# A change to a kernel

A Trainium2 kernel in Tile. Each change is traced through the code before it is run; then its result is given, and at the end why.

## The inputs

From the reference program:

~~~python
D_MODEL = 2048
BATCH = 1
SEQ = 512
DEPTH = 2
N_MIXERS = 2
NORM_EPS = 1e-6
GLA_HEADS = 4
GLA_QK = D_MODEL // 2
GLA_V = D_MODEL
GLA_DK = GLA_QK // GLA_HEADS
GLA_DV = GLA_V // GLA_HEADS
GLA_GATE_RANK = 16
GLA_GATE_TAU = 16.0
GLA_CHUNK = 64
GLA_IN = 2 * GLA_QK + 2 * GLA_V + GLA_GATE_RANK
MLA_HEADS = 16
MLA_Q_RANK = 512
MLA_KV_RANK = 512
MLA_NOPE = 128
MLA_ROPE = 64
MLA_V = 128
MLA_WIDTH = MLA_HEADS * MLA_V
MLA_IN = MLA_Q_RANK + MLA_KV_RANK + MLA_ROPE + MLA_WIDTH
ROPE_THETA = 10000.0
Q_BLOCK = 128
kernel_name = "hybrid_gla_mla_sandwich"
_drawn_inputs = setup_inputs
def setup_inputs(seed: int = 0) -> dict:
    key = jax.random.key(seed)
    ks = jax.random.split(key, 16)
    def w(k, shape):
        return jax.random.normal(k, shape, jnp.float32) * (shape[0] ** -0.5)
    def gain(k, n):
        return 1.0 + 0.05 * jax.random.normal(k, (n,), jnp.float32)
    x = jax.random.normal(ks[0], (BATCH, SEQ, D_MODEL), jnp.float32)
    positions = jnp.broadcast_to(jnp.arange(SEQ, dtype=jnp.int32)[None, :], (BATCH, SEQ))
    return {
        "x": x,
        "positions": positions,
        "l0_pre_norm": gain(ks[1], D_MODEL),
        "l0_gla_w_in": w(ks[2], (D_MODEL, GLA_IN)),
        "l0_gla_w_gk2": w(ks[3], (GLA_GATE_RANK, GLA_QK)),
        "l0_gla_b_gk": 0.1 * jax.random.normal(ks[4], (GLA_QK,), jnp.float32),
        "l0_gla_g_onorm": gain(ks[5], GLA_DV),
        "l0_gla_w_out": w(ks[6], (GLA_V, D_MODEL)),
        "l0_post_norm": gain(ks[7], D_MODEL),
        "l1_pre_norm": gain(ks[8], D_MODEL),
        "l1_mla_w_in": w(ks[9], (D_MODEL, MLA_IN)),
        "l1_mla_g_qa": gain(ks[10], MLA_Q_RANK),
        "l1_mla_w_qb": w(ks[11], (MLA_Q_RANK, MLA_HEADS * (MLA_NOPE + MLA_ROPE))),
        "l1_mla_g_kva": gain(ks[12], MLA_KV_RANK),
        "l1_mla_w_kvb": w(ks[13], (MLA_KV_RANK, MLA_HEADS * (MLA_NOPE + MLA_V))),
        "l1_mla_w_out": w(ks[14], (MLA_WIDTH, D_MODEL)),
        "l1_post_norm": gain(ks[15], D_MODEL),
    }
def setup_inputs(seed=0):
    import zlib
    import numpy as np
    out = dict(_drawn_inputs(seed))
    spreads = {}
    factors = {}
    for name, (base, spread) in spreads.items():
        noise = np.random.default_rng([zlib.crc32(name.encode()), seed]).standard_normal(out[name].shape)
        drawn = base * np.exp(spread * noise) if base else spread * noise
        out[name] = __import__('jax').numpy.asarray(drawn.astype(out[name].dtype))
    for name, factor in factors.items():
        out[name] = (out[name] * factor).astype(out[name].dtype)
    return out
~~~

## The kernel

This version passes the check below. Parts that the changes do not touch are left out, as marked.

~~~python
import math
import numpy as np
import concourse.bass as bass
from concourse import mybir
DT = mybir.dt
F32 = DT.float32
FR = DT.float32r
I32 = DT.int32
U8 = DT.uint8
BF16 = DT.bfloat16
AF = mybir.ActivationFunctionType
ALU = mybir.AluOpType
AX = mybir.AxisListType
P = 128
S = 512
D = 2048
ST = S // P
KT = D // P
EPS = 1e-6
GH = 4
GDK = 256
GDV = 512
GCH = 64
NCH = S // GCH
GRANK = 16
TAU = 16.0
MH = 16
NOPE = 128
ROPE = 64
# ... lines 30 to 32 left out
GQ0, GK0, GV0, GG0, GL0 = 0, 1024, 2048, 4096, 6144
# ... lines 34 to 36 left out
LN_EXP_SET = 6
MAGIC = 1.5 * 2.0 ** 23
def _parts(value, bits):
    out, rest = [], value
    for b in bits:
        e = math.floor(math.log2(abs(rest))) - b + 1
        part = math.floor(rest / 2.0 ** e) * 2.0 ** e
        out.append(part)
        rest -= part
    out.append(float(np.float32(rest)))
    return out
class Trunk:
    def __init__(self, tc, a):
        self.tc, self.nc, self.a = tc, tc.nc, a
    def slot(self, tag, shape, dtype, name):
        return self.sl.tile(shape, dtype, tag=tag, name=name)
    def tmp(self, shape, dtype, name):
        return self.sl.tile(shape, dtype, tag="tmp", name=name, bufs=6)
# ... lines 55 to 60 stand in the diff
        o = 0
        for c0, n in segs:
            nc.sync.dma_start(
# ... lines 64 to 71 stand in the diff
    def mm3(self, out, lh, ll, rh, rl, start, stop):
        t = self.nc.tensor
        t.matmul(out, lh, rh, start=start, stop=False)
        t.matmul(out, ll, rh, start=False, stop=False)
        t.matmul(out, lh, rl, start=False, stop=stop)
    def block_t(self, w, segs, hi, lo, nk, evac):
        nt = sum(n for _, n in segs) // P
        ps = [self.acc(f"acc{t}") for t in range(nt)]
        for k0 in range(0, nk, 2):
            wh, wl = self.chunk(w, k0, 2, segs)
            for t in range(nt):
                c = slice(t * P, (t + 1) * P)
                for kk in range(2):
                    k = k0 + kk
                    self.mm3(ps[t], wh[:, kk, c], wl[:, kk, c], hi[:, k, :], lo[:, k, :],
# ... lines 87 to 120 stand in the diff
    def total(self, parts, name):
        t = self.st.tile([P, 1], F32, tag="ssq", name=name, bufs=4)
        self.nc.vector.tensor_reduce(t, parts, axis=AX.X, op=ALU.add)
        return t
    def build(self):
        tc, a = self.tc, self.a
        from contextlib import ExitStack
        with ExitStack() as ctx:
            pool = lambda name, **k: ctx.enter_context(tc.tile_pool(name=name, **k))
            self.cp = pool("const", bufs=1)
            self.st = pool("stat", bufs=1)
            self.wp = pool("w", bufs=1)
            self.sl = pool("slots", bufs=1)
            self.dr = pool("dr", bufs=1, space=bass.MemoryType.DRAM)
            self.psm = pool("ps_mm", bufs=4, space=bass.MemoryType.PSUM)
            self.pss = pool("ps_sc", bufs=2, space=bass.MemoryType.PSUM)
            self.pst = pool("ps_t", bufs=2, space=bass.MemoryType.PSUM)
# ... lines 138 to 144 stand in the diff
                                lambda k: (self.act_hi[:, k, :], self.act_lo[:, k, :]),
                                self.between)
# ... lines 147 to 196 stand in the diff
        k = self.tmp([P, P], F32, "k")
        v.tensor_copy(ang, posi)
        v.tensor_scalar(ang, ang, invf, None, ALU.mult)
        for mult, bits in ((4096.0, (7, 7, 7, 7)), (1.0, (11, 11))):
            v.tensor_scalar(k, ang, 1.0 / (2.0 * math.pi * mult), MAGIC, ALU.mult, ALU.add)
            v.tensor_scalar(k, k, MAGIC, None, ALU.subtract)
            for part in _parts(2.0 * math.pi * mult, bits):
                v.scalar_tensor_tensor(ang, k, -part, ang, ALU.mult, ALU.add)
        lim = float(np.nextafter(np.float32(math.pi), np.float32(0)))
        sn = self.tmp([P, P], F32, "sn")
        v.tensor_scalar(sn, ang, lim, -lim, ALU.min, ALU.max)
        cs = self.tmp([P, P], F32, "cs")
        v.scalar_tensor_tensor(cs, sn, -1.0, sn, ALU.mult, ALU.max)
        v.tensor_scalar(cs, cs, -1.0, math.pi / 2, ALU.mult, ALU.add)
# ... lines 211 to 218 stand in the diff
        for i, t in enumerate((cs, nsn, sn)):
            nc.gpsimd.dma_start(self.trigd[i].rearrange("b f n -> (b f) n"), t)
    def rows_to_act(self, s, xrow, rstd, gains):
        nc = self.nc
        cols = slice(s * P, (s + 1) * P)
        for g in range(4):
            xn = self.tmp([P, 512], F32, "xn")
            nc.vector.scalar_tensor_tensor(xn, xrow[:, g * 512:(g + 1) * 512], rstd, gains[g],
                                           ALU.mult, ALU.mult)
            pt = self.pst.tile([P, 512], F32, tag="pt", name="xn_t")
            for j in range(4):
                nc.tensor.transpose(pt[:, j * P:(j + 1) * P], xn[:, j * P:(j + 1) * P], self.ident)
# ... lines 231 to 258 stand in the diff
            self.qk_block(h)
            if h:
                ps = [self.acc(f"v_acc{s}") for s in range(ST)]
                self.v_begin()
                self.block_s(w, GV0 + h * GDV, 512, 0, ps, hi, lo, KT, evac=self.v_evac)
            else:
                self.gate_block(h)
            self.scores(h)
            if h + 1 < GH:
                self.decays(h + 1)
            self.values(h)
        for h in range(GH):
            for vt in range(4):
                k = h * 4 + vt
                nc.scalar.copy(hi[:, k, :], self.sg[h][:, vt, :])
                nc.vector.tensor_tensor(lo[:, k, :], self.sg[h][:, vt, :],
                                        hi[:, k, :].bitcast(F32), ALU.subtract)
    def v_begin(self):
        self.vh = [self.slot(f"b{s}", [P, GDV], FR, f"v_hi{s}") for s in range(ST)]
        self.vl = [self.slot(f"b{4 + s}", [P, GDV], FR, f"v_lo{s}") for s in range(ST)]
# ... lines 279 to 316 stand in the diff
            nc.scalar.activation(t, t, AF.Ln, bias=1.0)
            b = self.tmp([P, S], F32, "b")
# ... lines 319 to 363 stand in the diff
        nc = self.nc
        g = self.tmp([P, 512], F32, "gate")
        nc.vector.tensor_scalar(g, ps, -85.0, None, ALU.max)
        nc.scalar.activation(out, g, AF.Exp, scale=-1.0)
        nc.scalar.activation(out, out, AF.Ln, bias=1.0)
        nc.scalar.activation(out, out, AF.Exp, scale=-1.0)
        nc.vector.tensor_tensor(out, out, g, ALU.mult)
    def gate_block(self, h):
        self.sg[h] = self.slot(f"g{h}", [P, 4, S], F32, f"sg{h}")
        self.block_t(self.a["l0_gla_w_in"], [(GG0 + h * GDV, GDV)], self.act_hi, self.act_lo, KT,
# ... lines 374 to 388 stand in the diff
        pa = self.pss.tile([P, 512], F32, tag="sc", name="a_diag")
# ... lines 390 to 419 stand in the diff
        nc, v, te = self.nc, self.nc.vector, self.nc.tensor
        at = lambda t, j: (t[0], t[1], t[2][:, 0:256], t[2][:, 256:384])[j]
        sg = self.sg[h]
        ssq = self.tmp([P, S], F32, "o_ssq")
        for vt in range(4):
            c = slice(vt * P, (vt + 1) * P)
            po = self.pst.tile([P, 512], F32, tag="pt", name="o_t")
            for j in range(ST):
                self.mm3(po[:, j * P:], self.vh[j][:, c], self.vl[j][:, c], at(self.at_h, j),
                         at(self.at_l, j), j == 0, j == ST - 1)
            if vt == 0:
                nc.scalar.activation(ssq, po, AF.Square)
            else:
                sq = self.tmp([P, S], F32, "o_sq")
                nc.scalar.activation(sq, po, AF.Square)
                v.tensor_tensor(ssq, ssq, sq, ALU.add)
            v.tensor_tensor(sg[:, vt, :], po, sg[:, vt, :], ALU.mult)
        pn = self.pst.tile([P, 512], F32, tag="pt", name="o_norm")
        te.matmul(pn, self.ones, ssq, start=True, stop=True)
        r = self.tmp([P, S], F32, "o_rstd")
        nc.scalar.activation(r, pn, AF.Ln, scale=1.0 / GDV, bias=self.eps)
        nc.scalar.activation(r, r, AF.Exp, scale=-0.5)
        for vt in range(4):
            g = self.gcol[:, R_GON + vt:R_GON + vt + 1]
            v.scalar_tensor_tensor(sg[:, vt, :], sg[:, vt, :], g, r, ALU.mult, ALU.mult)
    def out_proj(self, w, gpost, y_of, then):
# ... lines 446 to 451 left out
        hi, lo = Part(0), Part(1)
        gp = [self.gain_slots(f"b{16 + i}") for i in range(4)]
        for i in range(4):
            nc.gpsimd.dma_start(gp[i], gpost[None, i * 512:(i + 1) * 512].to_broadcast([P, 512]))
        self.yo = [None] * ST
        parts = [self.st.tile([P, 5], F32, tag=f"yparts{s}", name=f"yparts{s}") for s in range(ST)]
        def evac(i, c0, n, off):
            def f(s, ps):
                if self.yo[s] is None:
                    self.yo[s] = self.slot(f"g{s}", [P, D], F32, f"yo{s}")
                self.sumsq(ps[:, off:off + n], parts[s][:, i:i + 1])
                b = c0 // 512
                v.tensor_tensor(self.yo[s][:, c0:c0 + n], ps[:, off:off + n],
                                gp[b][:, c0 - b * 512:c0 - b * 512 + n], ALU.mult)
                if i == 4:
                    then(s, self.yo[s], self.rstd_of(self.total(parts[s], "y_ssq"), D, "y_rstd"))
            return f
        for i in range(3):
            ps = [self.acc(f"yo_acc{s}") for s in range(ST)]
            self.block_s(w, i * 512, 512, 0, ps, hi, lo, KT, evac=evac(i, i * 512, 512, 0))
        ps = [self.acc(f"yo_acc{s}") for s in range(ST)]
        self.block_s(w, 1536, 256, 0, ps, hi, lo, KT, evac=evac(3, 1536, 256, 0))
        self.block_s(w, 1792, 256, 256, ps, hi, lo, KT, evac=evac(4, 1792, 256, 256), resident=True)
    def gain_slots(self, tag):
        return self.slot(tag, [P, 512], F32, "gain")
    def between(self, s, yo, rstd):
        nc, v, a = self.nc, self.nc.vector, self.a
        if s == 0:
            self.gpre = [self.slot(f"b{20 + i}", [P, 512], F32, f"gpre{i}") for i in range(4)]
            for i in range(4):
                nc.gpsimd.dma_start(self.gpre[i],
                                    a["l1_pre_norm"][None, i * 512:(i + 1) * 512].to_broadcast([P, 512]))
        r = slice(s * P, (s + 1) * P)
        parts = self.st.tile([P, 4], F32, tag="parts", name="parts", bufs=2)
        for g in range(4):
            c = slice(g * 512, (g + 1) * 512)
            xo = self.slot(f"b{(s * 4 + g) % 8}", [P, 512], F32, "xo")
            nc.gpsimd.dma_start(xo, a["x"][0, r, c])
            v.scalar_tensor_tensor(yo[:, c], yo[:, c], rstd, xo, ALU.mult, ALU.add)
            self.sumsq(yo[:, c], parts[:, g:g + 1])
        nc.sync.dma_start(self.x1d[r, :], yo)
        r1 = self.rstd_of(self.total(parts, "x1_ssq"), D, "x1_rstd")
        self.rows_to_act(s, yo, r1, self.gpre)
    def finish(self, s, yo, rstd):
        nc, v, a = self.nc, self.nc.vector, self.a
        r = slice(s * P, (s + 1) * P)
        for g in range(4):
            c = slice(g * 512, (g + 1) * 512)
            xo = self.tmp([P, 512], F32, "xo")
            nc.gpsimd.dma_start(xo, self.x1d[r, c])
            v.scalar_tensor_tensor(yo[:, c], yo[:, c], rstd, xo, ALU.mult, ALU.add)
            nc.sync.dma_start(a["out"][0, r, c], yo[:, c])
    def mla(self):
        nc, a = self.nc, self.a
        w = a["l1_mla_w_in"]
        hi, lo = self.act_hi, self.act_lo
        cq = self.latent_begin(0, "cq")
        ps = [self.acc(f"cq_acc{s}") for s in range(ST)]
        self.block_s(w, MQ0, 256, 0, ps, hi, lo, KT, resident=True)
# ... lines 511 to 513 left out
        ps = [self.acc(f"ckv_acc{s}") for s in range(ST)]
        self.block_s(w, MKV0, 512, 0, ps, hi, lo, KT, evac=self.latent_evac)
# ... lines 516 to 530 left out
        for h in range(MH):
            if h < 1:
                th, tl = self.slot("b24", [P, S], FR, "y_hi"), self.slot("b25", [P, S], FR, "y_lo")
            elif h < 9:
                th = self.slot(f"b{2 * h - 2}", [P, S], FR, "y_hi")
                tl = self.slot(f"b{2 * h - 1}", [P, S], FR, "y_lo")
            elif h < 10:
                th, tl = self.slot("b22", [P, S], FR, "y_hi"), self.slot("b23", [P, S], FR, "y_lo")
            else:
                th, tl = hi[:, h - 10, :], lo[:, h - 10, :]
# ... lines 541 to 548 left out
    def latent_evac(self, s, ps):
        ssq = self.st.tile([P, 1], F32, tag="ssq", name="lat_ssq", bufs=4)
# ... lines 551 to 555 left out
    def latent_end(self, dst, row):
        nc = self.nc
        for k in range(RK):
            pt = self.pst.tile([P, 512], F32, tag="pt", name="lat_t")
# ... lines 560 to 566 left out
    def key_rope(self):
# ... lines 568 to 576 left out
        ps = self.acc("kr_acc")
        for c in range(2):
            raw = self.wp.tile([P, 8, ROPE], F32, tag="raw", name="kr_raw", bufs=3)
            nc.sync.dma_start(raw, a["l1_mla_w_in"][c * 8 * P:(c + 1) * 8 * P, MR0:MR0 + ROPE]
                              .rearrange("(k p) n -> p k n", p=P))
            wt = self.wp.tile([P, 8, 2 * ROPE], FR, tag="w_hi", name="kr_w", bufs=4)
# ... lines 583 to 608 left out
    def pair_chunk(self, w, c0, hd, cut, k0):
        nc = self.nc
        raw = self.wp.tile([P, 2, 2 * hd], F32, tag="raw", name="pw_raw", bufs=3)
# ... lines 612 to 616 left out
        hi = self.wp.tile([P, 2, 2 * hd], FR, tag="w_hi", name="pw_hi", bufs=4)
        lo = self.wp.tile([P, 2, 2 * hd], FR, tag="w_lo", name="pw_lo", bufs=4)
# ... lines 619 to 621 left out
    def project(self, p):
# ... lines 623 to 635 left out
        ps = [self.acc(f"q_acc{i}") for i in range(3)]
        ch = [self.pair_chunk(a["l1_mla_w_qb"], p * 2 * (NOPE + ROPE), NOPE + ROPE, NOPE, k0)
              for k0 in (0, 2)]
        for i in (2, 0, 1):
            c = slice(i * P, (i + 1) * P)
            for k in range(RK):
                wh, wl = ch[k // 2]
                self.mm3(ps[i], wh[:, k % 2, c], wl[:, k % 2, c], self.cq[0][k], self.cq[1][k],
# ... lines 644 to 646 left out
            else:
                sw = self.tmp([P, S], F32, "qr_sw")
                for g in range(4):
                    nc.scalar.copy(sw[32 * g:32 * g + 32], ps[i][32 * (g ^ 1):32 * (g ^ 1) + 32, :])
                t = self.tmp([P, S], F32, "qr_t")
                v.tensor_tensor(t, ps[i], self.cos, ALU.mult)
                v.tensor_tensor(sw, sw, self.sin, ALU.mult)
                v.tensor_tensor(t, t, sw, ALU.add)
                A, B = slice(0, ROPE), slice(ROPE, P)
                nc.scalar.copy(qr[0][A], t[A])
                v.tensor_tensor(qr[0][B], t[A], qr[0][A].bitcast(F32), ALU.subtract)
                nc.scalar.copy(qr[1][B], t[B])
                v.tensor_tensor(qr[1][A], t[B], qr[1][B].bitcast(F32), ALU.subtract)
        ch = [self.pair_chunk(a["l1_mla_w_kvb"], p * 4 * NOPE, 2 * NOPE, NOPE, k0) for k0 in (0, 2)]
        for i in range(2):
            pk = self.acc(f"k_acc{i}")
            c = slice(i * P, (i + 1) * P)
            for k in range(RK):
                wh, wl = ch[k // 2]
                self.mm3(pk, wh[:, k % 2, c], wl[:, k % 2, c], self.ckv[0][k], self.ckv[1][k],
                         k == 0, k == RK - 1)
            self.split_from(pk, *kn[i])
        for s2 in range(2):
            pv = self.acc(f"v_acc{s2}")
            for i in range(2):
                r = slice((s2 * 2 + i) * P, (s2 * 2 + i + 1) * P)
                for k in range(RK):
                    wh, wl = ch[k // 2]
                    self.mm3(pv[:, i * 256:(i + 1) * 256], self.ckv[0][k][:, r], self.ckv[1][k][:, r],
                             wh[:, k % 2, 256:512], wl[:, k % 2, 256:512], k == 0, k == RK - 1)
            self.split_from(pv, ah[:, b + 4 + s2, :], al[:, b + 4 + s2, :])
    def attend(self, p):
        nc, v, te = self.nc, self.nc.vector, self.nc.tensor
        qn, kn, vv, qr = self.pairs[p]
        for hh in range(2):
            h = 2 * p + hh
            probs = []
            for i in range(ST):
                n = (i + 1) * P
                r = slice(i * P, n)
                sc = self.pss.tile([P, 512], F32, tag="sc", name="sc")
                self.mm3(sc[:, 0:n], qn[hh][0][:, r], qn[hh][1][:, r], kn[hh][0][:, 0:n],
                         kn[hh][1][:, 0:n], True, False)
                te.matmul(sc[:, 0:n], qr[hh][:, r], self.krh[:, 0:n], start=False, stop=False)
                te.matmul(sc[:, 0:n], qr[hh][:, r], self.krl[:, 0:n], start=False, stop=True)
                v.copy_predicated(sc[:, r], self.m_future, self.big)
                m = self.st.tile([P, 1], F32, tag="mx", name="mx", bufs=4)
                v.tensor_reduce(m, sc[:, 0:n], axis=AX.X, op=ALU.max)
                nm = self.st.tile([P, 1], F32, tag="nmx", name="nmx", bufs=4)
                v.tensor_scalar(nm, m, -SCALE, None, ALU.mult)
                pr = self.tmp([P, S], F32, "pr")
                sm = self.st.tile([P, 1], F32, tag="sm", name="sm", bufs=4)
                nc.scalar.activation(pr[:, 0:n], sc[:, 0:n], AF.Exp, scale=SCALE, bias=nm, accum_out=sm)
                rs = self.st.tile([P, 1], F32, tag="rs", name="rs", bufs=4)
                v.reciprocal(rs, sm)
                v.tensor_scalar(pr[:, 0:n], pr[:, 0:n], rs, None, ALU.mult)
                probs.append(pr)
            th = [self.slot(f"b{16 + i}", [P, n], FR, f"pt_h{i}") for i, n in enumerate((512, 384, 384))]
            tl = [self.slot(f"b{19 + i}", [P, n], FR, f"pt_l{i}") for i, n in enumerate((512, 384, 384))]
            for g, js in enumerate(((0,), (1,), (2, 3))):
                pt = self.pst.tile([P, 512], F32, tag="pt", name="pt")
                o = 0
                for j in js:
                    for i in range(j, ST):
                        te.transpose(pt[:, o:o + P], probs[i][:, j * P:(j + 1) * P], self.ident)
                        o += P
                self.split_from(pt[:, 0:o], th[g], tl[g])
            at = lambda t, j: (t[0], t[1], t[2][:, 0:256], t[2][:, 256:384])[j]
            po = self.pst.tile([P, 512], F32, tag="pt", name="o_t")
            for j in range(ST):
                c = slice(hh * P, (hh + 1) * P)
                self.mm3(po[:, j * P:], vv[j][0][:, c], vv[j][1][:, c], at(th, j), at(tl, j),
                         j == 0, j == ST - 1)
            y = self.gates[h // 4][:, h % 4, :]
            v.tensor_tensor(y, po, y, ALU.mult)
_INS = ["x", "positions", "l0_pre_norm", "l0_gla_w_in", "l0_gla_w_gk2", "l0_gla_b_gk",
        "l0_gla_g_onorm", "l0_gla_w_out", "l0_post_norm", "l1_pre_norm", "l1_mla_w_in",
        "l1_mla_g_qa", "l1_mla_w_qb", "l1_mla_g_kva", "l1_mla_w_kvb", "l1_mla_w_out", "l1_post_norm"]
def _constants():
    cf = np.zeros((P, P + 1), np.float32)
    cf[:, 0:P] = np.eye(P, dtype=np.float32)
    inv = 10000.0 ** (-np.arange(0, ROPE, 2, dtype=np.float64) / ROPE)
# ... lines 729 to 737 stand in the diff
    from concourse.bass_utils import run_bass_kernel_spmd
    nc = bacc.Bacc("TRN2", target_bir_lowering=False, num_devices=1)
    given = {n: np.ascontiguousarray(inputs[n]) for n in _INS}
    given.update(_constants())
    arrays, a = {}, {}
    for n, x in given.items():
        arrays[f"in_{n}_dram"] = x
        a[n] = nc.dram_tensor(f"in_{n}_dram", x.shape, DT.from_np(x.dtype), kind="ExternalInput").ap()
    a["out"] = nc.dram_tensor("out_0_dram", (1, S, D), F32, kind="ExternalOutput").ap()
    with tile.TileContext(nc) as tc:
        Trunk(tc, a).build()
    r = run_bass_kernel_spmd(nc, [arrays], core_ids=[0])
    return r.results[0]["out_0_dram"]
~~~

## The check

Each version is built for the chip and then run in the instruction-level simulator with its race detector on. The run must end, and the outputs must be finite and agree with the reference within bounds. A version can fail by a data race, a semaphore race, a deadlock, NaN or inf, wrong values, a read of memory that it has not written, or a refusal by the build. The simulator fills memory that was never written with NaN and refuses most reads of bytes that still belong to an earlier tile. Tile gives a tile its slot at its first write; tiles of one tag take their slots in the order in which the code first writes them, while other ready work may be reordered; a deadlock over slots is found when the kernel is built.

## Change 1, to the kernel above

~~~diff
--- before.py
+++ after.py
@@ -55,6 +55,8 @@
     def acc(self, name):
         return self.psm.tile([P, 512], F32, tag="mm", name=name)
     def chunk(self, w, k0, nk, segs):
+        return self.chunk_split(self.chunk_load(w, k0, nk, segs))
+    def chunk_load(self, w, k0, nk, segs):
         nc = self.nc
         wd = sum(n for _, n in segs)
         raw = self.wp.tile([P, nk, wd], F32, tag="raw", name="w_raw", bufs=3)
@@ -64,8 +66,11 @@
                 raw[:, :, o:o + n],
                 w[k0 * P:(k0 + nk) * P, c0:c0 + n].rearrange("(k p) n -> p k n", p=P))
             o += n
-        hi = self.wp.tile([P, nk, wd], FR, tag="w_hi", name="w_hi", bufs=4)
-        lo = self.wp.tile([P, nk, wd], FR, tag="w_lo", name="w_lo", bufs=4)
+        return raw
+    def chunk_split(self, raw):
+        nc = self.nc
+        hi = self.wp.tile(list(raw.shape), FR, tag="w_hi", name="w_hi", bufs=4)
+        lo = self.wp.tile(list(raw.shape), FR, tag="w_lo", name="w_lo", bufs=4)
         nc.scalar.copy(hi, raw)
         nc.vector.tensor_tensor(lo, raw, hi.bitcast(F32), ALU.subtract)
         return hi, lo
@@ -87,34 +92,37 @@
                              k == 0, k == nk - 1)
                 if k0 + 2 == nk:
                     evac(t, ps[t])
+    def part_s(self, s, k0, w, ps, cols, hi, lo, nk):
+        r = slice(s * P, (s + 1) * P)
+        for kk in range(w[0].shape[1]):
+            k = k0 + kk
+            self.mm3(ps[s][:, cols], hi[:, k, r], lo[:, k, r], w[0][:, kk, :], w[1][:, kk, :],
+                     k == 0, k == nk - 1)
     def block_s(self, w, c0, width, off, ps, hi, lo, nk, evac=None, resident=False):
         step = 1024 // width
         cols = slice(off, off + width)
-        def part(s, k0, wh, wl):
-            r = slice(s * P, (s + 1) * P)
-            for kk in range(step):
-                k = k0 + kk
-                self.mm3(ps[s][:, cols], hi[:, k, r], lo[:, k, r], wh[:, kk, :], wl[:, kk, :],
-                         k == 0, k == nk - 1)
-            if evac is not None and k0 + step == nk:
-                evac(s, ps[s])
+        ks = range(0, nk, step)
         if resident:
-            ws = [self.chunk(w, k0, step, [(c0, width)]) for k0 in range(0, nk, step)]
+            ws = [self.chunk(w, k0, step, [(c0, width)]) for k0 in ks]
             for s in range(ST):
-                for i, (wh, wl) in enumerate(ws):
-                    part(s, i * step, wh, wl)
+                for k0, wt in zip(ks, ws):
+                    self.part_s(s, k0, wt, ps, cols, hi, lo, nk)
+                if evac is not None:
+                    evac(s, ps[s])
         else:
-            for k0 in range(0, nk, step):
-                wh, wl = self.chunk(w, k0, step, [(c0, width)])
+            for k0 in ks:
+                wt = self.chunk(w, k0, step, [(c0, width)])
                 for s in range(ST):
-                    part(s, k0, wh, wl)
+                    self.part_s(s, k0, wt, ps, cols, hi, lo, nk)
+                    if evac is not None and k0 + step == nk:
+                        evac(s, ps[s])
     def split_from(self, ps, hi, lo):
         self.nc.scalar.copy(hi, ps)
         self.nc.vector.tensor_tensor(lo, ps, hi.bitcast(F32), ALU.subtract)
     def rstd_of(self, ssq, n, name, width=1):
         r = self.st.tile([P, width], F32, tag="rstd", name=name, bufs=6)
         self.nc.scalar.activation(r, ssq, AF.Ln, scale=1.0 / n, bias=self.eps)
-        self.nc.scalar.activation(r, r, AF.Exp, scale=-0.5)
+        self.last_norm = self.nc.scalar.activation(r, r, AF.Exp, scale=-0.5)
         return r
     def sumsq(self, src, acc_col):
         self.nc.scalar.activation(self.junk[:, :src.shape[-1]], src, AF.Square, accum_out=acc_col)
@@ -138,7 +146,7 @@
             self.act_hi = self.sl.tile([P, KT, S], FR, tag="act_hi", name="act_hi")
             self.act_lo = self.sl.tile([P, KT, S], FR, tag="act_lo", name="act_lo")
             self.x1d = self.dr.tile([S, D], F32, name="x1d")
-            self.constants()
+            self.ln_exp_set()
             self.start()
             self.gla()
             ssq = self.out_proj(a["l0_gla_w_out"], a["l0_post_norm"],
@@ -147,50 +155,82 @@
             self.mla()
             self.out_proj(a["l1_mla_w_out"], a["l1_post_norm"],
                           lambda k: (self.yh[k], self.yl[k]), self.finish)
+    def ln_exp_set(self):
+        nc = self.nc
+        return nc.scalar.add_instruction(mybir.InstLoadActFuncSet(
+            name=nc.get_next_instruction_name(), act_func_set_id=LN_EXP_SET, ins=[], outs=[]))
+    def start(self):
+        nc, a, cp = self.nc, self.a, self.cp
+        xs = a["x"][0]
+        xt = [self.slot(f"g{s}", [P, D], F32, f"x{s}") for s in range(ST)]
+        rows4 = self.tmp([ST, 512], F32, "gain_rows")
+        sel = self.tmp([ST, 4 * P], F32, "row_select")
+        cf = cp.tile([P, P + 1], F32, name="cf")
+        for g in range(4):
+            c = slice(g * 512, (g + 1) * 512)
+            nc.sync.dma_start(xt[0][:, c], xs[0:P, c])
+            if g == 0:
+                nc.scalar.dma_start(rows4, a["l0_pre_norm"].rearrange("(r c) -> r c", c=512))
+                nc.scalar.dma_start(sel, a["select"])
+                nc.scalar.dma_start(cf, a["consts"])
+        self.ident, self.invf = cf[:, 0:P], cf[:, P:P + 1]
+        self.eps = cp.tile([P, 1], F32, name="eps")
+        nc.vector.memset(self.eps, EPS)
+        self.junk = cp.tile([P, 512], BF16, name="junk")
+        gpre = [self.slot(f"b{16 + i}", [P, 512], F32, f"gpre{i}") for i in range(4)]
+        for g in range(4):
+            pt = self.pss.tile([P, 512], F32, tag="sc", name="gain_b")
+            nc.tensor.matmul(pt, sel[:, g * P:(g + 1) * P], rows4, start=True, stop=True)
+            nc.scalar.copy(gpre[g], pt)
+        w = a["l0_gla_w_in"]
+        load = lambda i: self.chunk_load(w, 4 * i, 4, [(GV0, 256)])
+        raws = [load(0)]
+        nc.sync.dma_start(xt[1], xs[P:2 * P, :])
+        raws += [load(1), load(2)]
+        nc.sync.dma_start(xt[2], xs[2 * P:3 * P, :])
+        ws = []
+        self.v_ps = [self.acc(f"v_acc{s}") for s in range(ST)]
+        for s in range(ST):
+            parts = self.st.tile([P, 4], F32, tag="parts", name="parts", bufs=2)
+            for g in range(4):
+                self.sumsq(xt[s][:, g * 512:(g + 1) * 512], parts[:, g:g + 1])
+            rstd = self.rstd_of(self.total(parts, "x_ssq"), D, "x_rstd")
+            self.rows_to_act(s, xt[s], rstd, gpre)
+            for i in range(4):
+                if s == 0:
+                    if i == 3:
+                        raws.append(load(3))
+                        nc.sync.dma_start(xt[3], xs[3 * P:4 * P, :])
+                    ws.append(self.chunk_split(raws[i]))
+                self.part_s(s, 4 * i, ws[i], self.v_ps, slice(0, 256), self.act_hi, self.act_lo, KT)
     def constants(self):
         nc, a, cp = self.nc, self.a, self.cp
-        xs = a["x"][0]
-        self.xt = []
-        for s in range(ST):
-            t = self.slot(f"g{s}", [P, D], F32, f"x{s}")
-            nc.sync.dma_start(t, xs[s * P:(s + 1) * P, :])
-            self.xt.append(t)
         q = nc.gpsimd
-        q2 = nc.scalar
         posi = self.tmp([P, P], I32, "posi")
         for b in range(ST):
-            q2.dma_start(posi[b * 32:(b + 1) * 32, :],
-                         a["positions"][0:1, b * P:(b + 1) * P].to_broadcast([32, P]))
-        cf = cp.tile([P, P + 1], F32, name="cf")
-        q2.dma_start(cf, a["consts"])
-        self.ident, invf = cf[:, 0:P], cf[:, P:P + 1]
-        gpre = [self.slot(f"b{21 + i}", [P, 512], F32, f"gpre{i}") for i in range(4)]
-        for i in range(4):
-            q.dma_start(gpre[i], a["l0_pre_norm"][None, i * 512:(i + 1) * 512].to_broadcast([P, 512]))
-        self.gpre = gpre
+            q.dma_start(posi[b * 32:(b + 1) * 32, :],
+                        a["positions"][0:1, b * P:(b + 1) * P].to_broadcast([32, P]))
         cm = cp.tile([P, 2 * P], U8, name="cm")
         mi = self.tmp([P, 2 * P], I32, "masks")
         q.dma_start(mi, a["masks"])
         nc.vector.tensor_copy(cm, mi)
-        self.m_chunk, self.m_future = cm[:, 0:P], cm[:, P:2 * P]
+        self.m_past, self.m_future = cm[:, 0:P], cm[:, P:2 * P]
         rows = self.tmp([P, P], F32, "rows")
         for r0, name in ((R_BGK, "l0_gla_b_gk"), (R_GON, "l0_gla_g_onorm"),
                          (R_GQA, "l1_mla_g_qa"), (R_GKV, "l1_mla_g_kva")):
             n = a[name].shape[0] // P
             q.dma_start(rows[r0:r0 + n, :], a[name].rearrange("(r c) -> r c", c=P))
-        self.eps = cp.tile([P, 1], F32, name="eps")
-        nc.vector.memset(self.eps, EPS)
         self.ones = cp.tile([P, P], F32, name="ones")
         nc.gpsimd.memset(self.ones, 1.0)
         big = cp.tile([P, 1], F32, name="big")
         nc.gpsimd.memset(big, -3.0e38)
         self.big = big.to_broadcast([P, P])
-        self.junk = cp.tile([P, 512], BF16, name="junk")
-        self.trig(posi, invf)
         pt = self.pst.tile([P, 512], F32, tag="pt", name="gcols")
         nc.tensor.transpose(pt[:, 0:NROWS], rows[0:NROWS, :], self.ident[0:NROWS, 0:NROWS])
         self.gcol = cp.tile([P, NROWS], F32, name="gcol")
         nc.vector.tensor_copy(self.gcol, pt[:, 0:NROWS])
+        with self.tc.issue_after(self.last_norm.ins):
+            self.trig(posi, self.invf)
     def trig(self, posi, invf):
         nc, v = self.nc, self.nc.vector
         ang = self.tmp([P, P], F32, "ang")
@@ -211,8 +251,7 @@
         nc.scalar.activation(cs, cs, AF.Sin)
         last = nc.scalar.activation(sn, sn, AF.Sin)
         with self.tc.issue_after(last.ins):
-            self.ln_exp = nc.scalar.add_instruction(mybir.InstLoadActFuncSet(
-                name=nc.get_next_instruction_name(), act_func_set_id=LN_EXP_SET, ins=[], outs=[]))
+            self.ln_exp = self.ln_exp_set()
         nsn = self.tmp([P, P], F32, "nsn")
         v.tensor_scalar(nsn, sn, -1.0, None, ALU.mult)
         self.trigd = self.dr.tile([3, ST, 32, P], F32, name="trigd")
@@ -231,28 +270,17 @@
             self.split_from(pt.rearrange("p (k n) -> p k n", n=P),
                             self.act_hi[:, 4 * g:4 * g + 4, cols],
                             self.act_lo[:, 4 * g:4 * g + 4, cols])
-    def start(self):
-        nc = self.nc
-        for s in range(ST):
-            parts = self.st.tile([P, 4], F32, tag="parts", name="parts", bufs=2)
-            for g in range(4):
-                self.sumsq(self.xt[s][:, g * 512:(g + 1) * 512], parts[:, g:g + 1])
-            ssq = self.total(parts, "x_ssq")
-            with self.tc.issue_after(self.ln_exp.ins):
-                rstd = self.rstd_of(ssq, D, "x_rstd")
-            self.rows_to_act(s, self.xt[s], rstd, self.gpre)
     def gla(self):
         nc, a = self.nc, self.a
         w = a["l0_gla_w_in"]
         hi, lo = self.act_hi, self.act_lo
         self.vh, self.vl, self.sg = None, None, [None] * GH
-        self.restart = None
-        ps = [self.acc(f"v_acc{s}") for s in range(ST)]
-        self.block_s(w, GV0, 256, 0, ps, hi, lo, KT, resident=True)
+        self.constants()
         self.v_begin()
-        self.block_s(w, GV0 + 256, 256, 256, ps, hi, lo, KT, evac=self.v_evac)
+        self.block_s(w, GV0 + 256, 256, 256, self.v_ps, hi, lo, KT, evac=self.v_evac)
         self.gk_low()
-        self.decays(0)
+        with self.tc.issue_after(self.ln_exp.ins):
+            self.decays(0)
         for h in range(GH):
             if h:
                 self.gate_block(h)
@@ -279,38 +307,52 @@
     def v_evac(self, s, ps):
         self.split_from(ps, self.vh[s], self.vl[s])
     def gk_low(self):
-        nc, a = self.nc, self.a
+        nc, v, a = self.nc, self.nc.vector, self.a
         raw = self.tmp([P, KT, GRANK], F32, "gkl_raw")
         nc.gpsimd.dma_start(raw, a["l0_gla_w_in"][:, GL0:GL0 + GRANK].rearrange("(k p) n -> p k n", p=P))
-        wl = self.tmp([P, KT, 2 * GRANK], FR, "gkl_w")
+        wl = self.slot("g3", [P, KT, 3 * GRANK], FR, "gkl_w")
+        nc.gpsimd.memset(wl[:, :, GRANK:2 * GRANK].bitcast(F32), 0.0)
         nc.scalar.copy(wl[:, :, 0:GRANK], raw)
-        nc.vector.tensor_tensor(wl[:, :, GRANK:], raw, wl[:, :, 0:GRANK].bitcast(F32), ALU.subtract)
+        v.tensor_tensor(wl[:, :, 2 * GRANK:], raw, wl[:, :, 0:GRANK].bitcast(F32), ALU.subtract)
+        m = 3 * GRANK
         ps = self.acc("gkl_acc")
         for k in range(KT):
-            nc.tensor.matmul(ps[0:2 * GRANK, :], wl[:, k, :], self.act_hi[:, k, :], start=k == 0, stop=False)
-            nc.tensor.matmul(ps[0:2 * GRANK, :], wl[:, k, :], self.act_lo[:, k, :], start=False, stop=k == KT - 1)
-        t = self.slot("g3", [2 * GRANK, 1024 + 512], F32, "gk2")
-        for i in range(2):
-            nc.gpsimd.dma_start(t[i * GRANK:(i + 1) * GRANK, 0:1024], a["l0_gla_w_gk2"])
-        nc.vector.tensor_copy(t[:, 1024:], ps[0:2 * GRANK, :])
-        self.wgk2, self.gkl = t[:, 0:1024], t[:, 1024:]
+            nc.tensor.matmul(ps[0:m, :], wl[:, k, :], self.act_hi[:, k, :], start=k == 0, stop=False)
+            nc.tensor.matmul(ps[0:m, :], wl[:, k, :], self.act_lo[:, k, :], start=False, stop=k == KT - 1)
+        A, B, C = slice(0, GRANK), slice(32, 32 + GRANK), slice(64, 64 + GRANK)
+        w2 = self.slot("b24", [96, 512], F32, "w2a"), self.slot("b20", [96, 512], F32, "w2b")
+        self.w2 = self.slot("g2", [96, 1024], FR, "w2_r")
+        for i, t in enumerate(w2):
+            c = slice(i * 512, (i + 1) * 512)
+            nc.gpsimd.memset(t, 0.0)
+            for r in (A, B, C):
+                nc.gpsimd.dma_start(t[r, :], a["l0_gla_w_gk2"][:, c])
+            nc.scalar.copy(self.w2[:, c], t)
+            v.tensor_tensor(self.w2[B, c], t[B, :], self.w2[B, c].bitcast(F32), ALU.subtract)
+        g = self.tmp([GRANK, S], F32, "gkl")
+        nc.scalar.copy(g, ps[B, :])
+        v.tensor_tensor(g, ps[A, :], g, ALU.add)
+        self.g2 = self.slot("g1", [96, S], FR, "gkl_r")
+        nc.gpsimd.memset(self.g2.bitcast(F32), 0.0)
+        nc.scalar.copy(self.g2[A, :], g)
+        nc.scalar.copy(self.g2[B, :], g)
+        v.tensor_tensor(self.g2[C, :], g, self.g2[A, :].bitcast(F32), ALU.subtract)
         self.restart = self.slot("b25", [P, S], F32, "restart")
         nc.gpsimd.memset(self.restart, 1.0)
-        nc.gpsimd.memset(self.restart.rearrange("p (c t) -> p c t", t=GCH)[:, :, 0:1], 0.0)
+        nc.gpsimd.memset(self.restart.rearrange("p (j t) -> p j t", t=P)[:, :, 0:1], 0.0)
     def decays(self, h):
         nc, v = self.nc, self.nc.vector
-        ch = lambda t: t.rearrange("p (c t) -> p c t", t=GCH)
-        self.eb = [self.slot(f"b{14 + d}", [P, S], F32, f"eb{d}") for d in range(2)]
-        self.enb = [self.slot(f"b{16 + d}", [P, S], F32, f"enb{d}") for d in range(2)]
-        self.etl = [self.slot(f"b{18 + d}", [P, S], F32, f"etl{d}") for d in range(2)]
-        self.ecl = self.slot("b20", [P, 2, ST, GCH], F32, "ecl")
-        tot = self.st.tile([P, 2, NCH], F32, tag="tot", name="tot", bufs=1)
-        bs = []
+        tl = lambda t: t.rearrange("p (j t) -> p j t", t=P)
+        names = ("eqm", "ekm", "eqs", "eke")
+        self.e = [[self.slot(f"b{14 + 2 * i + d}", [P, S], F32, f"{n}{d}") for d in range(2)]
+                  for i, n in enumerate(names)]
+        eqm, ekm, eqs, eke = self.e
+        tot = self.st.tile([P, 2, 3], F32, tag="tot", name="tot", bufs=1)
         for d in range(2):
             j = h * 2 + d
             bias = self.gcol[:, R_BGK + j:R_BGK + j + 1]
             z = self.pss.tile([P, 512], F32, tag="sc", name="z")
-            nc.tensor.matmul(z, self.wgk2[:, j * P:(j + 1) * P], self.gkl, start=True, stop=True)
+            nc.tensor.matmul(z, self.w2[:, j * P:(j + 1) * P], self.g2, start=True, stop=True)
             t = self.tmp([P, S], F32, "soft")
             nc.scalar.activation(t, z, AF.Abs, bias=bias)
             nc.scalar.activation(t, t, AF.Exp, scale=-1.0)
@@ -319,45 +361,29 @@
             v.tensor_scalar(b, z, bias, 0.0, ALU.add, ALU.min)
             v.tensor_tensor(t, b, t, ALU.subtract)
             v.tensor_tensor_scan(b, self.restart, t, 0.0, ALU.mult, ALU.add)
-            nc.scalar.activation(self.eb[d], b, AF.Exp, scale=1.0 / TAU)
-            nc.scalar.activation(self.enb[d], b, AF.Exp, scale=-1.0 / TAU)
-            v.tensor_copy(tot[:, d, :, None], ch(b)[:, :, GCH - 1:GCH])
-            bs.append(b)
-        tl = self.st.tile([P, 2, NCH], F32, tag="tl", name="tl", bufs=1)
-        v.tensor_copy(tl, tot)
-        v.tensor_tensor(tl[:, :, 0::2], tot[:, :, 0::2], tot[:, :, 1::2], ALU.add)
-        for d in range(2):
-            t = self.tmp([P, NCH, GCH], F32, "tl_b")
-            v.tensor_tensor(t, tl[:, d, :, None].to_broadcast([P, NCH, GCH]), ch(bs[d]), ALU.subtract)
-            nc.scalar.activation(self.etl[d], t.rearrange("p c t -> p (c t)"), AF.Exp, scale=1.0 / TAU)
-            u = self.tmp([P, ST, GCH], F32, "cl_b")
-            v.tensor_tensor(u, tot[:, d, 0::2, None].to_broadcast([P, ST, GCH]), ch(bs[d])[:, 0::2, :],
-                            ALU.subtract)
-            nc.scalar.activation(self.ecl[:, d], u, AF.Exp, scale=1.0 / TAU)
-        pre = self.st.tile([P, 2, NCH], F32, tag="pre", name="pre", bufs=1)
-        for d in range(2):
-            v.tensor_tensor_scan(pre[:, d, :], self.ones[:, 0:NCH], tot[:, d, :], 0.0, ALU.mult, ALU.add)
-        fd = self.st.tile([P, 2, 12], F32, tag="fd", name="fd", bufs=1)
-        o = 0
-        for jt in range(3):
-            n = 6 - 2 * jt
-            v.tensor_tensor(fd[:, :, o:o + n], pre[:, :, 2 * jt + 1:7],
-                            pre[:, :, 2 * jt + 1:2 * jt + 2].to_broadcast([P, 2, n]), ALU.subtract)
-            o += n
-        self.fd = self.st.tile([P, 2, 12], F32, tag="fde", name="fde", bufs=1)
-        nc.scalar.activation(self.fd, fd, AF.Exp, scale=1.0 / TAU)
+            nc.scalar.activation(eqs[d], b, AF.Exp, scale=1.0 / TAU)
+            v.tensor_tensor(tl(t), tl(b), tl(b)[:, :, GCH - 1:GCH].to_broadcast([P, ST, P]), ALU.subtract)
+            nc.scalar.activation(eqm[d], t, AF.Exp, scale=1.0 / TAU)
+            nc.scalar.activation(ekm[d], t, AF.Exp, scale=-1.0 / TAU)
+            u = self.tmp([P, S], F32, "to_end")
+            v.tensor_tensor(tl(u), tl(b)[:, :, P - 1:P].to_broadcast([P, ST, P]), tl(b), ALU.subtract)
+            nc.scalar.activation(eke[d], u, AF.Exp, scale=1.0 / TAU)
+            ends = tl(b)[:, 1:3, P - 1]
+            v.tensor_copy(tot[:, d, 0::2], ends)
+            v.tensor_tensor(tot[:, d, 1:2], tot[:, d, 0:1], tot[:, d, 2:3], ALU.add)
+        self.between_tiles = self.st.tile([P, 2, 3], F32, tag="btw", name="btw", bufs=1)
+        nc.scalar.activation(self.between_tiles, tot, AF.Exp, scale=1.0 / TAU)
     def qk_block(self, h):
-        nc, v = self.nc, self.nc.vector
-        eb, enb, etl, ecl = self.eb, self.enb, self.etl, self.ecl
-        ch = lambda t: t.rearrange("p (c t) -> p c t", t=GCH)
+        v = self.nc.vector
+        eqm, ekm, eqs, eke = self.e
         def evac(t, ps):
             d = t % 2
             if t < 2:
-                v.scalar_tensor_tensor(eb[d], ps, GDK ** -0.5, eb[d], ALU.mult, ALU.mult)
+                v.scalar_tensor_tensor(eqm[d], ps, GDK ** -0.5, eqm[d], ALU.mult, ALU.mult)
+                v.scalar_tensor_tensor(eqs[d], ps, GDK ** -0.5, eqs[d], ALU.mult, ALU.mult)
             else:
-                v.tensor_tensor(enb[d], ps, enb[d], ALU.mult)
-                v.tensor_tensor(etl[d], ps, etl[d], ALU.mult)
-                v.tensor_tensor(ecl[:, d], ch(ps)[:, 0::2, :], ecl[:, d], ALU.mult)
+                v.tensor_tensor(ekm[d], ps, ekm[d], ALU.mult)
+                v.tensor_tensor(eke[d], ps, eke[d], ALU.mult)
         self.block_t(self.a["l0_gla_w_in"], [(GQ0 + h * GDK, GDK), (GK0 + h * GDK, GDK)],
                      self.act_hi, self.act_lo, KT, evac)
     def silu(self, out, ps):
@@ -374,15 +400,12 @@
                      lambda t, ps: self.silu(self.sg[h][:, t, :], ps))
     def scores(self, h):
         nc, v, te = self.nc, self.nc.vector, self.nc.tensor
-        qe, ke, kt, kc = self.eb, self.enb, self.etl, self.ecl
-        qj0 = [self.slot(f"b{21 + d}", [P, 384], F32, f"qj0{d}") for d in range(2)]
-        qj1 = [self.slot(f"b{23 + d}", [P, 384], F32, f"qj1{d}") for d in range(2)]
+        qm, km, qs, ke = self.e
+        qf = [self.slot(f"b{22 + d}", [P, 384], F32, f"qf{d}") for d in range(2)]
         for d in range(2):
-            for dst, c0, f0, n in ((qj0[d][:, 0:384], 2, 0, 6), (qj1[d][:, 0:256], 4, 6, 4),
-                                   (qj1[d][:, 256:384], 6, 10, 2)):
-                v.tensor_tensor(dst.rearrange("p (c t) -> p c t", t=GCH),
-                                qe[d][:, c0 * GCH:].rearrange("p (c t) -> p c t", t=GCH),
-                                self.fd[:, d, f0:f0 + n, None].to_broadcast([P, n, GCH]), ALU.mult)
+            for i, c in enumerate((2, 3, 3)):
+                v.tensor_scalar(qf[d][:, i * P:(i + 1) * P], qs[d][:, c * P:(c + 1) * P],
+                                self.between_tiles[:, d, i:i + 1], None, ALU.mult)
         self.at_h = [self.slot(f"b{8 + i}", [P, n], FR, f"at_h{i}") for i, n in enumerate((512, 384, 384))]
         self.at_l = [self.slot(f"b{11 + i}", [P, n], FR, f"at_l{i}") for i, n in enumerate((512, 384, 384))]
         at = lambda t, j: (t[0], t[1], t[2][:, 0:256], t[2][:, 256:384])[j]
@@ -390,30 +413,25 @@
         for j in range(ST):
             c = slice(j * P, (j + 1) * P)
             for d in range(2):
-                te.matmul(pa[:, c], ke[d][:, c], qe[d][:, c], start=d == 0, stop=d == 1)
-        pb = self.pss.tile([P, 512], F32, tag="sc", name="a_half")
-        for j in range(ST):
-            for d in range(2):
-                te.matmul(pb[0:GCH, j * GCH:(j + 1) * GCH], kc[:, d, j, :],
-                          qe[d][:, (2 * j + 1) * GCH:(2 * j + 2) * GCH], start=d == 0, stop=d == 1)
+                te.matmul(pa[:, c], km[d][:, c], qm[d][:, c], start=d == 0, stop=d == 1)
         dg = self.tmp([P, ST, P], F32, "a_dg")
         nc.gpsimd.memset(dg, 0.0)
-        v.copy_predicated(dg, self.m_chunk[:, None, :].to_broadcast([P, ST, P]),
+        v.copy_predicated(dg, self.m_past[:, None, :].to_broadcast([P, ST, P]),
                           pa.rearrange("p (j c) -> p j c", c=P))
-        nc.scalar.copy(dg[0:GCH, :, GCH:P], pb[0:GCH, 0:ST * GCH].rearrange("p (j c) -> p j c", c=GCH))
         for j in range(ST):
             hi, lo = at(self.at_h, j)[:, 0:P], at(self.at_l, j)[:, 0:P]
             nc.scalar.copy(hi, dg[:, j, :])
             v.tensor_tensor(lo, dg[:, j, :], hi.bitcast(F32), ALU.subtract)
         p0 = self.pss.tile([P, 512], F32, tag="sc", name="a_off0")
-        for d in range(2):
-            te.matmul(p0[:, 0:384], kt[d][:, 0:P], qj0[d], start=d == 0, stop=d == 1)
+        p1 = self.pss.tile([P, 512], F32, tag="sc", name="a_off1")
+        for ps, j, q, o, n in ((p0, 0, lambda d: qs[d][:, P:2 * P], 0, P),
+                               (p0, 0, lambda d: qf[d][:, 0:2 * P], P, 2 * P),
+                               (p1, 1, lambda d: qs[d][:, 2 * P:3 * P], 0, P),
+                               (p1, 1, lambda d: qf[d][:, 2 * P:3 * P], P, P),
+                               (p1, 2, lambda d: qs[d][:, 3 * P:4 * P], 2 * P, P)):
+            for d in range(2):
+                te.matmul(ps[:, o:o + n], ke[d][:, j * P:(j + 1) * P], q(d), start=d == 0, stop=d == 1)
         self.split_from(p0[:, 0:384], self.at_h[0][:, P:512], self.at_l[0][:, P:512])
-        p1 = self.pss.tile([P, 512], F32, tag="sc", name="a_off1")
-        for d in range(2):
-            te.matmul(p1[:, 0:256], kt[d][:, P:2 * P], qj1[d][:, 0:256], start=d == 0, stop=d == 1)
-        for d in range(2):
-            te.matmul(p1[:, 256:384], kt[d][:, 2 * P:3 * P], qj1[d][:, 256:384], start=d == 0, stop=d == 1)
         self.split_from(p1[:, 0:256], self.at_h[1][:, P:384], self.at_l[1][:, P:384])
         self.split_from(p1[:, 256:384], self.at_h[2][:, P:256], self.at_l[2][:, P:256])
     def values(self, h):
@@ -729,9 +747,10 @@
     cf[:, P] = np.tile(inv.astype(np.float32), 4)
     i, j = np.arange(P)[:, None], np.arange(P)[None, :]
     masks = np.zeros((P, 2 * P), np.int32)
-    masks[:, 0:P] = (i // GCH == j // GCH) & (i <= j)
+    masks[:, 0:P] = i <= j
     masks[:, P:] = j > i
-    return {"consts": cf, "masks": masks}
+    return {"consts": cf, "masks": masks,
+            "select": np.repeat(np.eye(ST, dtype=np.float32), P, axis=1)}
 def kernel(**inputs):
     import concourse.bacc as bacc
     import concourse.tile as tile
~~~

### Trace

1. The diff, hunk by hunk.
- `chunk` is split into `chunk_load` (tag `raw`, bufs 3) and `chunk_split` (tags `w_hi`, `w_lo`, bufs 4).
- `part_s` becomes a method, and `block_s` calls it. `rstd_of` records `last_norm`.
- `start` now loads x into `g0`..`g3`, loads `rows4`, `sel` and `cf`, broadcasts gains by matmul through tag `sc` into `b16`..`b19`, and runs the first V half into `v_ps`.
- `constants` moves into `gla`, with `trig` behind `last_norm`. `ln_exp_set` is called twice.
- `gk_low` puts `gkl_w` in `g3`, `w2a`/`w2b` in `b24`/`b20`, `w2_r` in `g2`, `gkl_r` in `g1` and `restart` in `b25`.
- `decays` restarts per 128 tokens and writes `e` in `b14`..`b21`. `qk_block` and `scores` follow it, with `qf` in `b22`, `b23`.
- The mask becomes `i <= j`, and an input `select` is added.

2. Weight loads in `start`. `raws` 0, 1, 2 fill the three `raw` slots. `load(3)` comes at `s == 0, i == 3`, after splits 0 to 2, so its DMA waits for split 0, which needs raw 0 and x0's norm. x3 stands behind it in the code, and nothing for `s == 0` needs x3. `ws` keeps four `w_hi` and four `w_lo`, equal to bufs 4, through `s == 3`. No cycle here.

3. Accumulation in `v_ps`. Each `s` has its own bank. For i = 0, k = 0 starts; i = 3 ends at k = 15 with stop. The second half, columns 256:512, starts later in that bank. The Trainium skill's PSUM page says a first matmul clears the bank's written bits, not its data; the first half is already complete, so its sums stay.

4. Gain broadcast. `sel[:, g*P:(g+1)*P]` is [4,128] with ones in row g, because `np.repeat(eye(4), 128, axis=1)` gives that. The product is gain row g on all 128 partitions. Both operands are DMA-written before the read.

5. Do the moved names have writers? `ident`, `eps` and `junk` are set in `start` before `sumsq`, `rstd_of` and `rows_to_act`. `gcol` and `m_past` are set in `constants`, before `decays(0)` and `scores`. `between` sets its own `gpre`. `ln_exp` is set in `trig` before `gla` reads it.

6. Low-rank gate arithmetic. `gkl_w` columns are hi 0:16, zero 16:32, lo 32:48, so `ps[32:48]` is the lo product; adding it to `ps[0:16]` gives the gate. `w2` rows hold hi, lo, hi at 0, 32, 64, and `g2` rows hold hi, hi, lo. The products are hi·hi, lo·hi and hi·lo, with zeros elsewhere from the memsets. Every row of the 96 is written. Each vector op reads SBUF inputs that share a start quadrant, or one PSUM and one SBUF input.

7. Decay arithmetic. `eqm` = exp((b−b_mid)/16) and `ekm` is its inverse, with roughly 64 steps either side of the reference, so the exponents stay of order a few units. `tot` holds tile 1, tiles 1+2, and tile 2. `qf` uses query tiles 2, 3, 3 with entries 0, 1, 2: keys 0→2 cross tile 1, 0→3 cross tiles 1 and 2, 1→3 cross tile 2. The five matmul groups fill `p0[0:384]` and `p1[0:384]` in the order the splits read. Values agree.

8. Lifetimes of the `g` slots. `slots` has bufs 1, so one tile owns each of `g0`..`g3`. `self.g2 = self.slot("g1", [96, S], FR, "gkl_r")` and `self.w2 = self.slot("g2", ...)`. Both are read by `nc.tensor.matmul(z, self.w2[:, j * P:(j + 1) * P], self.g2, ...)` in every `decays(h)`. The calls are `decays(0)` before the loop, then `decays(h + 1)` after `scores(h)` for h = 0, 1, 2. Last reader: `decays(3)`, in trip h = 2. Who else wants `g1`? `gate_block` does: `self.sg[h] = self.slot(f"g{h}", [P, 4, S], F32, f"sg{h}")`.

9. Trips by hand.
- h = 0: `gate_block(0)` takes `g0`, free since x0. `decays(1)` reads `g1`, `g2`.
- h = 1: `if h: self.gate_block(h)` makes sg1 in `g1`. Its first write is in `silu`, `nc.scalar.activation(out, g, AF.Exp, scale=-1.0)`. It must wait for `gkl_r`'s release, hence for `decays(3)`.
- The previous occupant in the passing code was one `gk2` tile in `g3`, wanted again only by `gate_block(3)` after `decays(3)`. That distance is gone for `g1` and `g2`.

10. Can reordering let `decays(3)` run ahead of sg1? The four `g` tiles of `gate_block(1)` take four of the six `tmp` slots and stay until `v.tensor_tensor(out, out, g, ALU.mult)`. `qk_block(1)`, `scores(1)` and `decays(2)` do not read sg1: with two `tmp` slots left, `soft`, `b`, then `to_end` after `soft` frees, can still proceed. Then `values(1)`: vt 0 fills one `pt` bank and vt 1 the other, and both wait at `v.tensor_tensor(sg[:, vt, :], po, sg[:, vt, :], ALU.mult)` for sg1. vt 2 has no `pt` bank, so at_h/at_l of head 1 stay live, and `o_ssq` holds a fifth `tmp` slot.

11. Trip h = 2. `gate_block(2)` wants `g2`, held by `w2_r` until the same `decays(3)`. Its four accumulators fill all four `mm` banks; `silu` needs a `tmp` slot for each, and at most one is left. So at least three `mm` banks remain occupied, and `qk_block(2)`, needing four accumulators, cannot finish. Its `evac` writes into the `e` tiles, and `scores(2)` reads them; `decays(3)` needs those slots `b14`..`b21` back. Independently, `scores(2)` leaves p0 and p1 in the two `sc` banks because their splits need at_h, so `decays(3)`'s `z` would find no bank. The circle closes: sg1 waits for `decays(3)`, which waits for `scores(2)`, which waits for `values(1)` and the accumulators, which wait for sg1 and sg2.

12. Remaining slots. `b20` passes from `w2b` to `eke0` after the copies into `w2_r`; `b24` is free after `w2a`; `b25` holds `restart` into `decays(3)`, with no other GLA user. These close.

13. Weighing. Arithmetic, flags and operand rules held where printed. The slot circle over `g1` and `g2` exists on every schedule, and is found at the build, before any value is computed. The forecast is a deadlock over tile slots.

Verdict before the run: it deadlocks (chance of passing: 4 in 100).

### Result

The version deadlocked.

~~~text
DeadlockException: Deadlock detected!
Tile sg1_1626 (needed by I-1855, InstActivation from kernel.py::393) is waiting for a slot of tag 'g1' of pool 'slots' (bufs=1); all of that tag's slots are held by gkl_r_863.
Tile o_t_2549 (needed by I-2550, InstMatmult from kernel.py::79) is waiting for a slot of tag 'pt' of pool 'ps_t' (bufs=2); all of that tag's slots are held by o_t_2517, o_t_2532.
Tile acc0_2861 (needed by I-2872, InstMatmult from kernel.py::79) is waiting for a slot of tag 'mm' of pool 'ps_mm' (bufs=4); all of that tag's slots are held by acc0_2593, acc1_2594, acc2_2595, acc3_2596.
Tile w_hi_2992 (needed by I-2994, InstTensorCopy from kernel.py::74) is waiting for a slot of tag 'w_hi' (without tag= or offset=, a tile's tag is its name) of pool 'w' (bufs=4); all of that tag's slots are held by w_hi_2868, w_hi_2899, w_hi_2930, w_hi_2961.
Tile w_raw_3082 (needed by I-3083, InstDMACopy from kernel.py::65) is waiting for a slot of tag 'raw' of pool 'w' (bufs=3); all of that tag's slots are held by w_raw_2989, w_raw_3020, w_raw_3051.
If the tiles on a line above must be live at the same time, raise bufs= for their tag or give some of them another tag.
  line 766, in kernel: with tile.TileContext(nc) as tc:
~~~

## Trying a fix

Steps 8 to 11 found this circle: sg1_1626 waits for gkl_r_863 in g1, and w2_r would block g2 next. Both lifetimes end at decays(3). Only g3 is wanted later, so one tile there must hold both, with gkl_w moved out to g1.

~~~diff
--- before.py
+++ after.py
@@ -311,5 +311,5 @@
         raw = self.tmp([P, KT, GRANK], F32, "gkl_raw")
         nc.gpsimd.dma_start(raw, a["l0_gla_w_in"][:, GL0:GL0 + GRANK].rearrange("(k p) n -> p k n", p=P))
-        wl = self.slot("g3", [P, KT, 3 * GRANK], FR, "gkl_w")
+        wl = self.slot("g1", [P, KT, 3 * GRANK], FR, "gkl_w")
         nc.gpsimd.memset(wl[:, :, GRANK:2 * GRANK].bitcast(F32), 0.0)
         nc.scalar.copy(wl[:, :, 0:GRANK], raw)
@@ -322,5 +322,6 @@
         A, B, C = slice(0, GRANK), slice(32, 32 + GRANK), slice(64, 64 + GRANK)
         w2 = self.slot("b24", [96, 512], F32, "w2a"), self.slot("b20", [96, 512], F32, "w2b")
-        self.w2 = self.slot("g2", [96, 1024], FR, "w2_r")
+        gk2 = self.slot("g3", [96, 1024 + S], FR, "gk2")
+        self.w2 = gk2[:, 0:1024]
         for i, t in enumerate(w2):
             c = slice(i * 512, (i + 1) * 512)
@@ -333,5 +334,5 @@
         nc.scalar.copy(g, ps[B, :])
         v.tensor_tensor(g, ps[A, :], g, ALU.add)
-        self.g2 = self.slot("g1", [96, S], FR, "gkl_r")
+        self.g2 = gk2[:, 1024:]
         nc.gpsimd.memset(self.g2.bitcast(F32), 0.0)
         nc.scalar.copy(self.g2[A, :], g)
~~~

The joint tile needs 1536 of the 2048 columns of g3, so the space does not grow. Its last read is in decays(3), before gate_block(3) wants g3. gkl_w leaves g1 after the gkl_acc matmuls, so sg1 and sg2 wait for nothing late. The two column ranges do not overlap. The values and the new order around ln_exp were hidden by the deadlock and remain the risk, though the printed arithmetic closes. Chance of passing: 83 in 100.

The patched version passed the check.

The run confirms that the joint tile in `g3` closes the circle and that values and order hold in the simulator; it was not run on a chip. It cures the fault and keeps the change. "w2_r would block g2 next" is not shown, since no run held `w2_r` alone, and it does not follow from the code: `decays(3)` reads nothing of `sg2` and comes before `values(2)`. So "one tile there must hold both" is too strong as well; the joint tile is one cure. Nor was the move of `gkl_w` to `g1` tested alone.

## Why change 1 failed

A tile in a tag with one buffer gives up its slot only after its last reader. That reader therefore has to be able to run without the tag's next tile, on any schedule that keeps the dependences and the order of first writes. The rule comes from the single buffer of `slots` and from the order of the head loop. Before the change `gk2` sat in `g3`, which only `gate_block(3)` wants in that loop, after `decays(3)`.

On a chip. The build stops while the instructions are being ordered, so no program exists and nothing reaches a chip.

The trace in hindsight. Steps 8 and 9 decided it, naming `gkl_r` in `g1` and its last reader in trip h = 2; the message confirms this, and also the two full `pt` slots and four full `mm` slots of steps 10 and 11. The second hold named, `w2_r` in `g2`, is not in the message, and the patched version drops that tile together with `gkl_r`. Step 13's circle over `g2` is therefore not shown by either run, and it does not close on its own. With `sg1` free, `gate_block(2)` would hold four `tmp` slots for `sg2`, and by step 10's own count `qk_block(2)`, `scores(2)` and `decays(3)` could run with the other two and release `w2_r`.

Step 10's count of `tmp` slots holds: the `mm` banks could pass on to `gate_block(2)` only after `silu` had read all four accumulators of `gate_block(1)` into `gate` tiles, and those wait for `sg1`. No `tmp` wait is listed because the next `tmp` tile in code order is `o_sq` of vt 2, whose `o_t` has no bank. The gate tiles of `gate_block(2)` stand behind it, so all four `mm` banks stay full. Step 11 is false where it has `scores(2)` leave p0 and p1 in the two `sc` banks: its matmuls read the `e` tiles that `qk_block(2)` has not filled, and its `dg` stands behind `o_sq` of vt 2 too, so `pa` would keep one bank. The circle over `sg1` does not need that part.

Step 2 is false where it says that split 0 needs x0's norm: `chunk_split` reads only `raw`. Its conclusion does not rest on that. The pass bears out the arithmetic of steps 6 and 7 for the simulator.

To carry over. When a change moves an operand that is read across a head loop into a single-buffer tag, compare its last read with the first write of the next tile of that tag, trip by trip. Where the next tile is wanted first, ask whether the last read can still be reached without it. Here `g1` and `g2` were wanted before `decays(3)`, while `g3` was not; `decays(3)` could not be reached while `sg1` waited, because `values(1)` lies between them, but no reader of `sg2` outside `gate_block(2)` lies before it.
